# A change to a kernel

A Trainium2 kernel in raw Bass. Each change is traced through the code before it is run; then its result is given, and at the end why.

## The inputs

From the reference program:

~~~python
D_MODEL = 1024
BATCH = 1
SEQ = 512
DEPTH = 1
CHUNK = 64
QBLK = 128
N_HEADS_A = 4
HEAD_DIM_A = 64
V_DIM_A = 2 * HEAD_DIM_A
ATTN_WIDTH = N_HEADS_A * V_DIM_A
CONV_WIDTH = D_MODEL // 2
CONV_K = 31
N_REL_BUCKETS = 32
REL_MAX_DIST = 128
N_GROUPS = 8
EXPERTS_PER_GROUP = 8
N_EXPERTS = N_GROUPS * EXPERTS_PER_GROUP
TOP_K = 2
D_EXPERT = D_MODEL // 2
MOE_BLK = 128
EPS = 1e-6
Q_COLS = N_HEADS_A * 2 * HEAD_DIM_A
K_COLS = N_HEADS_A * 2 * HEAD_DIM_A
V_COLS = ATTN_WIDTH
GLU_COLS = 2 * CONV_WIDTH
GATE_COLS = 2 * D_MODEL
IN_COLS = Q_COLS + K_COLS + V_COLS + GLU_COLS + GATE_COLS
kernel_name = "hybrid_diffattn_conformer_hmoe_block"
_drawn_inputs = setup_inputs
def setup_inputs(seed: int = 0) -> dict:
    key = jax.random.key(seed)
    ks = jax.random.split(key, 26)
    def nrm(k, shape, scale):
        return jax.random.normal(k, shape, jnp.float32) * scale
    L, D = DEPTH, D_MODEL
    return {
        "x": nrm(ks[0], (BATCH, SEQ, D), 1.0),
        "w_in": nrm(ks[1], (L, D, IN_COLS), D ** -0.5),
        "lambda_q1": nrm(ks[2], (L, HEAD_DIM_A), 0.1),
        "lambda_k1": nrm(ks[3], (L, HEAD_DIM_A), 0.1),
        "lambda_q2": nrm(ks[4], (L, HEAD_DIM_A), 0.1),
        "lambda_k2": nrm(ks[5], (L, HEAD_DIM_A), 0.1),
        "g_subln": 1.0 + nrm(ks[6], (L, V_DIM_A), 0.02),
        "rel_bias": nrm(ks[7], (N_REL_BUCKETS, N_HEADS_A), 0.2),
        "w_attn_up": nrm(ks[8], (L, ATTN_WIDTH, D), ATTN_WIDTH ** -0.5),
        "w_dw": nrm(ks[9], (L, CONV_K, CONV_WIDTH), CONV_K ** -0.5),
        "b_dw": nrm(ks[10], (L, CONV_WIDTH), 0.02),
        "g_conv_ln": 1.0 + nrm(ks[11], (L, CONV_WIDTH), 0.02),
        "b_conv_ln": nrm(ks[12], (L, CONV_WIDTH), 0.02),
        "w_conv_pw2": nrm(ks[13], (L, CONV_WIDTH, D), CONV_WIDTH ** -0.5),
        "b_conv_pw2": nrm(ks[14], (L, D), 0.02),
        "w_out": nrm(ks[15], (L, D, D), D ** -0.5),
        "g_mix": 1.0 + nrm(ks[16], (L, D), 0.02),
        "g_ffn": 1.0 + nrm(ks[17], (L, D), 0.02),
        "w_router_group": nrm(ks[18], (L, D, N_GROUPS), D ** -0.5),
        "b_router_group": nrm(ks[19], (L, N_GROUPS), 0.01),
        "w_router_expert": nrm(ks[20], (L, D, N_EXPERTS), D ** -0.5),
        "b_router_expert": nrm(ks[21], (L, N_EXPERTS), 0.01),
        "w_exp_gate": nrm(ks[22], (L, N_EXPERTS, D, D_EXPERT), D ** -0.5),
        "w_exp_up": nrm(ks[23], (L, N_EXPERTS, D, D_EXPERT), D ** -0.5),
        "w_exp_down": nrm(ks[24], (L, N_EXPERTS, D_EXPERT, D), D_EXPERT ** -0.5),
        "g_final": 1.0 + nrm(ks[25], (D,), 0.02),
    }
def setup_inputs(seed=0):
    import zlib
    import numpy as np
    out = dict(_drawn_inputs(seed))
    spreads = {}
    factors = {'g_subln': 10.534,
     'g_conv_ln': 13.082,
     'b_conv_ln': 13.62,
     'b_conv_pw2': 10.194,
     'b_router_group': 25.118,
     'b_router_expert': 30.363,
     'g_final': 7.924,
     'lambda_k2': 2.728,
     'g_ffn': 5.582}
    for name, (base, spread) in spreads.items():
        noise = np.random.default_rng([zlib.crc32(name.encode()), seed]).standard_normal(out[name].shape)
        drawn = base * np.exp(spread * noise) if base else spread * noise
        out[name] = __import__('jax').numpy.asarray(drawn.astype(out[name].dtype))
    for name, factor in factors.items():
        out[name] = (out[name] * factor).astype(out[name].dtype)
    return out
~~~

## The kernel

This version passes the check below. Parts that the changes do not touch are left out, as marked.

~~~python
import math
from contextlib import ExitStack
import numpy as np
import concourse.bass as bass
from concourse import mybir
F32 = mybir.dt.float32
I32 = mybir.dt.int32
U32 = mybir.dt.uint32
F32R = mybir.dt.float32r
ALU = mybir.AluOpType
ACT = mybir.ActivationFunctionType
X = mybir.AxisListType.X
P = 128
SEQ, D = 512, 1024
T = SEQ // P
KD = D // P
CHUNK = 64
HEADS, HD, VD = 4, 64, 128
CW = 512
KC = CW // P
TAPS = 31
# ... lines 22 to 40 left out
VEC_ROWS = [("g_mix", KD), ("b_pw2", KD), ("b_dw", KC), ("g_ln", KC), ("b_ln", KC), ("g_sub", 1)]
VEC, NVEC = {}, 0
for _n, _r in VEC_ROWS:
    VEC[_n] = NVEC
# ... lines 45 to 82 left out
def plan():
    tiles = [("vec", 0)]
    tiles += [("xT", c) for c in range(KD)]
    tiles += GLU + [("strip", h) for h in range(HEADS)]
    tiles += [("q", m) for m in range(HEADS)] + [("k", m) for m in range(HEADS)]
    tiles += [("v", t) for t in range(T)]
    for m in range(2 * KD):
        tiles.append(("gate", m))
        if m == 5:
            tiles.append(("mean", 0))
        if m == 8:
            tiles.append(("var", 0))
    tiles += [("yc", 0), ("yc", 1)] + [("oT", h) for h in range(HEADS)]
# ... lines 96 to 121 left out
def conv_groups():
    done, groups = [0] * KC, []
# ... lines 124 to 130 left out
    for m in range(KC - 1):
        take(EARLY[m], m + 1)
    take(KC * TAPS - sum(EARLY), KC)
# ... lines 134 to 136 left out
def block_kernel(nc, a, out):
# ... lines 138 to 140 left out
    bias_dram = nc.dram_tensor("bias_rows", [HEADS, 5 * P], F32, kind="Internal").ap()
    with ExitStack() as ctx:
# ... lines 143 to 148 left out
        def ps(name, shape):
            return ctx.enter_context(nc.psum_tensor("ps_" + name, shape, F32))
# ... lines 151 to 161 left out
        scratch, scratch_r = overlaid("scratch", [P, 4096])
        work, work_r = overlaid("work", [P, WORK + 64])
        v_sb = work[:, 0:2048].rearrange("p (t n) -> p t n", n=CW)
        conv = work[:, 2048:4096].rearrange("p (c s) -> p c s", s=SEQ)
        strip = work[:, 4096:6144].rearrange("p (h s) -> p h s", s=SEQ)
        pad = work[:, 6144:6144 + KC * (SEQ + TAPS - 1)].rearrange("p (c s) -> p c s", s=SEQ + TAPS - 1)
# ... lines 168 to 171 left out
        taps_row = sb("taps_row", [TAPS, CW])
        rb_sb = sb("rb_sb", [BUCKETS, HEADS])
# ... lines 174 to 176 left out
        vec = sb("vec", [P, NVEC])
        taps = sb("taps", [P, KC, TAPS])
# ... lines 179 to 183 left out
        ring_r = ring_half_r[:, :, :, :].rearrange("p (r a) b c -> p r (a b) c", r=NRING)
        dense = dense_half[:, :, :, :].rearrange("p a b c -> p (a b c)")
        dense_r = dense_half_r[:, :, :, :].rearrange("p a b c -> p (a b c)")
        gates = dense[:, 0:16 * SEQ].rearrange("p (m s) -> p m s", s=SEQ)
        w_high = {name: ring_r[:, 2, :, :] for name in CHUNKS[:9]}
        w_high["v"] = dense_r[:, 8 * SEQ:16 * SEQ].rearrange("p (c n) -> p c n", n=NW)
        def high_of(n):
            at = (n % 4) * P
            return w_high[PIECES[n][0]][:, :, at:at + P]
        qT = dense[:, 16 * SEQ:20 * SEQ].rearrange("p (m s) -> p m s", s=SEQ)
        kT = dense[:, 20 * SEQ:24 * SEQ].rearrange("p (m s) -> p m s", s=SEQ)
        w_low = {name: ring_r[:, PLACE[name], :, :] for name in CHUNKS[:9]}
# ... lines 196 to 202 stand in the diff
        gates_r = dense_r[:, 0:16 * SEQ].rearrange("p (m s) -> p m s", s=SEQ)
        w_o1 = dense[:, 16 * SEQ:24 * SEQ].rearrange("p (c n) -> p c n", n=NW)
        w_o1_low = dense_r[:, 16 * SEQ:24 * SEQ].rearrange("p (c n) -> p c n", n=NW)
        u_hi = work_r[:, 4096:6144].rearrange("p (c s) -> p c s", s=SEQ)
        u_lo = work_r[:, 0:2048].rearrange("p (c s) -> p c s", s=SEQ)
        oT_hi, oT_lo = hT[:, 0:HEADS, :], hT[:, HEADS:2 * HEADS, :]
        wide_high = {"pw2": x_r[:, :, :], "up": scratch_r[:, :].rearrange("p (c n) -> p c n", c=KC)}
        wide_low = {name: ring_r[:, PLACE[name], :, :].rearrange("p (c h) n -> p c (h n)", c=KC) for name in ("pw2", "up")}
        def out_high(half, c, n=1):
            at = ((2048, 6144), (0, 4096))[half][c // 4] + c % 4 * NW
            return work_r[:, at:at + n * NW].rearrange("p (c n) -> p c n", n=NW)
# ... lines 214 to 218 left out
        onehot2 = scratch[:, 0:512].rearrange("p (t k s) -> p t k s", t=T, k=2)
        onehot = scratch[:, 512:768].rearrange("p (t s) -> p t s", t=T)
        rows_sb = scratch[:, 768:1280]
        hTb = scratch[:, 1280:1792].rearrange("p (c s) -> p c s", s=P)
        gsig = scratch[:, 2048:2304]
        act = scratch[:, 2304:2560]
        act_jf = act.rearrange("p (f j) -> p j f", j=2)
        actT = scratch[:, 2560:2816].rearrange("p (c s) -> p c s", s=P)
        y_sb = scratch[:, 2816:3840].rearrange("p (b s) -> p b s", b=2)
        g_fin = g_ffn
        def h2T(t):
            return scratch[:, t * D:(t + 1) * D].rearrange("p (c s) -> p c s", s=P)
# ... lines 231 to 246 left out
        hot_e, hot_sum = temp(2, T, NE), temp(T, NE)
        logits, sel, rank = temp(T, GROUPS + NE), temp(T, GROUPS, EPG), temp(T, NE)
        g_e, hot_g, hot_1, hot_2, le = (temp(T, EPG) for _ in range(5))
        gbest, code, m1, m2, d_e, gden, eden = (temp(T) for _ in range(7))
        eblk_b, table_m = temp(P, rows=NE), temp(MAXB, rows=NE)
        ecount, eblk, eend, ecmp = temp(1, rows=NE), temp(1, rows=NE), temp(1, rows=NE), temp(SEQ // BLK, rows=NE)
        over_64, extra = temp(T, AHEAD), temp(AHEAD)
        slot_of, crank, hot_c = temp(2 * T), temp(T, NE), temp(T, NE)
        ecap, erest, efirst, erest_b = temp(1, rows=NE), temp(1, rows=NE), temp(1, rows=NE), temp(P, rows=NE)
        cstart, over_c, starts_m = temp(NE), temp(T, AHEAD), temp(MAXB, rows=NE)
        first_slot, dest64, dblk, dpos = temp(NE), temp(2 * T), temp(2 * T), temp(2 * T)
        bank = [ps(f"proj{i}", [P, 512]) for i in range(NBANK)]
# ... lines 259 to 265 stand in the diff
        ps_y, ps_slots = ps_s[:, 0, :], ps_s[:, 1, :]
        in_const, in_const2, in_small, in_bcast = sem("in_const"), sem("in_const2"), sem("in_small"), sem("in_bcast")
        in_x = [sem(f"in_x{t}") for t in range(T)]
        in_ring = [sem(f"in_ring{i}") for i in range(NRING)]
        in_router = sem("in_router")
        bias_out, in_strip = sem("bias_out"), sem("in_strip")
        tile_done = sem("tile_done")
        bank_out = [sem(f"bank_out{i}") for i in range(NBANK)]
        link_v = sem("link_v")
        link_s = sem("link_s")
        x_sq, x_rms, xn_ready = sem("x_sq"), sem("x_rms"), sem("xn_ready")
        x_sq_s, table_set = sem("x_sq_s"), sem("table_set")
# ... lines 278 to 289 left out
        max_ready, exp_ready = sem("max_ready"), sem("exp_ready")
        a_ready, aT_done, aT_ready = sem("a_ready"), sem("aT_done"), sem("aT_ready")
        o_done, o_copied, o_sq = sem("o_done"), sem("o_copied"), sem("o_sq")
        o_mean, o_rms, on_ready = sem("o_mean"), sem("o_rms"), sem("on_ready")
        xc_ready, sq_ready = sem("xc_ready"), sem("sq_ready")
        ln_ready, u_ready = sem("ln_ready"), sem("u_ready")
# ... lines 296 to 311 left out
        y_free, y_ready, idx_ready = sem("y_free"), sem("y_ready"), sem("idx_ready")
        y_out = [sem(f"y_out{i}") for i in range(2)]
        listed = sem("listed")
        rest_ready, rest_done, starts_in, starts_done = sem("rest_ready"), sem("rest_done"), sem("starts_in"), sem("starts_done")
        hTs_ready = sem("hTs_ready")
        loop_v = sem("loop_v")
        in_gfin, in_y = sem("in_gfin"), [sem(f"in_y{t}") for t in range(T)]
        z_ready, z_sq, z_rms, fin_ready, out_done = sem("z_ready"), sem("z_sq"), sem("z_rms"), sem("fin_ready"), sem("out_done")
        col = [0]
        def cols(n):
            col[0] += n
            assert col[0] <= 512
# ... lines 324 to 330 stand in the diff
        wts = cols(2 * T)
        dest, cdest = cols(2 * T), cols(2 * T)
        small_i = sb("small_i", [P, MAXB], I32)
        count_i = sb("count_i", [1, 1], I32)
        start_i = sb("start_i", [1, MAXB], I32)
        slots = sb("slots", [P, MAXB])
        idx = sb("idx", [P, 2], U32)
        tick = sb("tick", [1, 3])
        osq_junk = sb("osq_junk", [P, 2, P])
        sq2 = sb("sq2", [P, 2, SEQ])
        ln = sb("ln", [P, SEQ])
        eps_col = small[:, 511:512]
        w_in = ap("w_in")[0].rearrange("(c p) n -> p c n", p=P)
        OQ, OK, OV, OG = 0, 512, 1024, 1536
        chunk_src = {
            "glu_b": w_in[:, :, OG + CW:OG + 2 * CW], "glu_a": w_in[:, :, OG:OG + CW],
            "q": w_in[:, :, OQ:OQ + NW], "k": w_in[:, :, OK:OK + NW], "v": w_in[:, :, OV:OV + NW],
        }
        for j in range(4):
            at = OG + 2 * CW + j * NW
# ... lines 351 to 359 left out
        def chunk(name):
            i = PLACE[name]
            if name in ("up", "pw2"):
                return ring[:, i, :, :].rearrange("p (c h) n -> p c (h n)", c=KC)
# ... lines 364 to 369 left out
        def copied(kind, m):
            return bank_out[AT[kind, m] % NBANK]
        def tile_out(eng, kind, m):
            eng.wait_ge(copied(kind, m), AT[kind, m] // NBANK + 1)
        def bank_of(kind, m):
            return bank[AT[kind, m] % NBANK]
        STEPS = HEADS * T
        block = ctx.enter_context(nc.Block())
        @block.sync
        def _(sp):
# ... lines 380 to 382 left out
            for name, rows in VEC_ROWS:
                src = {"g_mix": "g_mix", "b_pw2": "b_conv_pw2", "b_dw": "b_dw", "g_ln": "g_conv_ln",
                       "b_ln": "b_conv_ln", "g_sub": "g_subln"}[name]
# ... lines 386 to 415 left out
            def load_third(b, i, e, landed):
                dst = weights[:, place(b, 2 * i, 2), :, :]
                if i < 2:
                    sp.dma_start(dst.rearrange("p a c n -> p (a c n)"),
                                 (wg, wu)[i][e].rearrange("e p n -> (e p) n")).then_inc(landed[i], 16)
                else:
                    sp.dma_start(dst.rearrange("p a c n -> p a (c n)"),
                                 wd[e].rearrange("e p h n -> (e p) h n")).then_inc(landed[i], 16)
            sp.wait_ge(scores_done, STEPS)
# ... lines 425 to 452 left out
            for t in range(T):
                dst = dense[:, t * 2048:(t + 1) * 2048]
                sp.dma_start(dst, y_dram[4 * t * P:4 * (t + 1) * P, :].rearrange("(p r) n -> p (r n)", r=4))\
# ... lines 456 to 461 left out
        def _(pool):
# ... lines 463 to 478 left out
            for n in range(len(PIECES)):
                split(n)
                if n == 2:
                    pool.wait_ge(rb_ready, 2)
                    pool.dma_start(bias_dram, scratch[0:HEADS, 0:5 * P]).then_inc(bias_out, 16)
                if n == 3:
                    pool.wait_ge(bias_out, 16)
                    for h in range(HEADS):
# ... lines 487 to 490 left out
            def u_part(c):
                pool.wait_ge(u_high, c + 1)
                pool.tensor_tensor(u_lo[:, c, :], conv[:, c, :], u_hi[:, c, :].bitcast(F32), ALU.subtract).then_inc(u_low, 1)
# ... lines 494 to 503 left out
            pool.wait_ge(on_ready, STEPS)
            for c in range(KC):
# ... lines 506 to 545 left out
        def _(act_e):
            n_link = [0]
            def link(ins):
                n_link[0] += 1
                ins.then_inc(link_s, 1)
                act_e.wait_ge(link_s, n_link[0])
            act_e.dma_start(consts[:, 0:P], ap("consts")[:, 0:P]).then_inc(in_const, 16)
            act_e.wait_ge(eps_set, 1)
            act_e.activation(rms[:, 0:1], eps_col, ACT.Sqrt, bias=eps_col).then_inc(table_set, 1)
            act_e.wait_ge(table_set, 1)
            for t in range(T):
                if t % 2 == 0:
                    act_e.wait_ge(in_x[t + 1], 16)
                    act_e.activation(xn[:, t + 1, :], x[:, t + 1, :], ACT.Square, scale=D ** -0.5,
# ... lines 560 to 563 left out
                act_e.activation(rms[:, t:t + 1], ssq[:, t:t + 1], ACT.Sqrt, bias=eps_col).then_inc(x_rms, 1)
            def copy_bias():
                act_e.wait_ge(rb_done, 1)
                act_e.activation(scratch[0:HEADS, 0:512], ps_s[0:HEADS, 0, :], ACT.Copy).then_inc(rb_ready, 1)
                act_e.activation(scratch[0:HEADS, 512:640], ps_s[0:HEADS, 1, 0:P], ACT.Copy).then_inc(rb_ready, 1)
# ... lines 569 to 575 left out
            for c in range(KD):
                tile_ready(act_e, "xT", c)
                act_e.activation(hT[:, c, :], bank_of("xT", c)[:, :], ACT.Copy,
                                 scale=vec[:, VEC["g_mix"] + c:VEC["g_mix"] + c + 1]).then_inc(hT_high, 1)
# ... lines 580 to 586 left out
            for n, (name, m) in enumerate(GLU):
                if name == "glu_b":
                    tile_ready(act_e, "glu_b", m)
                    act_e.activation(sig_b[:, m, :], bank_of("glu_b", m)[:, :], ACT.Sigmoid)\
                        .then_inc(copied("glu_b", m), 1)
                high_part(4 + n)
            act_e.wait_ge(lam_sum, 2)
            act_e.activation(lam_e, lam_dot, ACT.Exp).then_inc(lam_exp, 1)
            for m in range(HEADS):
                tile_ready(act_e, "q", m)
                act_e.activation(qT[:, m, :], bank_of("q", m)[:, :], ACT.Copy, scale=HD ** -0.5)\
                    .then_inc(copied("q", m), 1)
                high_part(12 + m)
            for m in range(HEADS):
                tile_ready(act_e, "k", m)
                act_e.activation(kT[:, m, :], bank_of("k", m)[:, :], ACT.Copy).then_inc(copied("k", m), 1)
                for n in range(16, 20) if m == 0 else ():
                    high_part(n)
            for t in range(T):
                tile_ready(act_e, "v", t)
                act_e.activation(v_sb[:, t, :], bank_of("v", t)[:, :], ACT.Copy).then_inc(copied("v", t), 1)
                for n in range(20, 24) if t == 0 else ():
                    high_part(n)
            def exps(s):
                act_e.wait_ge(max_ready, s + 1)
# ... lines 612 to 618 stand in the diff
                act_e.wait_ge(aT_done, s + 1)
                if s >= 2:
                    act_e.wait_ge(o_done, s - 1)
                n = P * (s % T + 1)
                act_e.activation(aT[:, s % 2, 0:n], ps_t[:, 0:n], ACT.Copy).then_inc(aT_ready, 1)
            def keep_o(s):
                act_e.wait_ge(o_done, s + 1)
                act_e.activation(o_raw[:, s, :], ps_o[:, 0:P], ACT.Copy).then_inc(o_copied, 1)
                if s >= 2:
# ... lines 628 to 644 stand in the diff
                if s == 7:
                    for c in range(KC):
                        act_e.wait_ge(xc_ready, c + 1)
                        if c >= 2:
                            act_e.wait_ge(var_step, c - 1)
                        act_e.activation(sq2[:, c % 2, :], conv[:, c, :], ACT.Square, scale=CW ** -0.5)\
                            .then_inc(sq_ready, 1)
                if s == 9:
                    tile_ready(act_e, "var", 0)
                    act_e.activation(ln[:, :], bank_of("var", 0)[:, :], ACT.Sqrt, bias=eps_col)\
                        .then_inc(copied("var", 0), 1)
                if s >= 1:
                    keep_o(s - 1)
            act_e.wait_ge(o_mean, 1)
            act_e.activation(orms, osq, ACT.Sqrt, bias=eps_col).then_inc(o_rms, 1)
            def sigmoids(m):
                for g in (m + KD, m):
                    tile_out(act_e, "gate", g)
# ... lines 663 to 667 left out
            def out_high_part(q):
# ... lines 669 to 672 left out
                else:
                    chunk_ready(act_e, "o0")
                    act_e.wait_ge(u_low, KC)
                    tile_ready(act_e, "oT", HEADS - 1)
                act_e.activation(out_high(half, c, 2), out_weights(half)[:, c:c + 2, :], ACT.Copy).then_inc(out_w_high, 1)
            def merged_high(m):
                act_e.wait_ge(merged, m + 1)
                act_e.activation(gates_r[:, m + KD, :], bank_of("ya", m)[:, :], ACT.Copy).then_inc(m_high, 1)
            for c in range(KC):
                act_e.wait_ge(u_ready, c + 1)
                act_e.activation(u_hi[:, c, :], conv[:, c, :], ACT.Copy).then_inc(u_high, 1)
# ... lines 684 to 687 left out
            for h in range(HEADS):
                tile_ready(act_e, "oT", h)
                act_e.activation(oT_hi[:, h, :], bank_of("oT", h)[:, :], ACT.Copy, scale=gsub).then_inc(oT_high, 1)
# ... lines 691 to 707 left out
            def copy_h2T(t):
                tile_ready(act_e, "hT", 2 * t + 1)
                act_e.activation(h2T(t)[:, 4:8, :], bank_of("hT", 2 * t + 1)[:, :].rearrange("p (c s) -> p c s", s=P),
                                 ACT.Copy).then_inc(copied("hT", 2 * t + 1), 1)
            for t in range(T):
                tile_out(act_e, "out", 2 * t)
                tile_out(act_e, "out", 2 * t + 1)
                act_e.activation(h2[:, t, :], x[:, t, :], ACT.Square, scale=D ** -0.5,
                                 accum_out=ssq2[:, t:t + 1]).then_inc(x2_sq, 1)
                act_e.wait_ge(x2_sq, t + 1)
                act_e.activation(rms2[:, t:t + 1], ssq2[:, t:t + 1], ACT.Sqrt, bias=eps_col).then_inc(x2_rms, 1)
# ... lines 719 to 722 left out
            act_e.activation(g_e, g_e, ACT.Exp).then_inc(g_exp, 1)
            act_e.wait_ge(e_exp_in, 1)
            act_e.activation(d_e, d_e, ACT.Exp).then_inc(e_exp, 1)
            def block_scalar(b):
                act_e.wait_ge(gu_used, 2 * b + 2)
                act_e.activation(gsig, ps_gu[:, 0:256], ACT.Silu).then_inc(gsig_ready, 1)
# ... lines 729 to 742 left out
            for t in range(T):
                act_e.wait_ge(z_ready, t + 1)
                act_e.activation(h2[:, t, :], x[:, t, :], ACT.Square, scale=D ** -0.5,
                                 accum_out=ssq3[:, t:t + 1]).then_inc(z_sq, 1)
                act_e.wait_ge(z_sq, t + 1)
                act_e.activation(rms3[:, t:t + 1], ssq3[:, t:t + 1], ACT.Sqrt, bias=eps_col).then_inc(z_rms, 1)
        @block.vector
        def _(dve):
            n_link = [0]
            def link(ins):
                n_link[0] += 1
                ins.then_inc(link_v, 1)
                dve.wait_ge(link_v, n_link[0])
            dve.memset(small[:, 511:512], EPS).then_inc(eps_set, 1)
            def square_x(t):
                dve.wait_ge(in_x[t], 16)
                dve.tensor_tensor_reduce(out=xn[:, t, :], in0=x[:, t, :], in1=x[:, t, :], scale=1.0 / D, scalar=0.0,
                                         op0=ALU.mult, op1=ALU.add, accum_out=ssq[:, t:t + 1]).then_inc(x_sq, 1)
            def scale_x(t):
                dve.wait_ge(x_rms, t + 1)
                link(dve.reciprocal(rstd[:, t:t + 1], rms[:, t:t + 1]))
# ... lines 764 to 769 left out
            tile_ready(dve, "vec", 0)
            link(dve.tensor_copy(vec[:, :], bank_of("vec", 0)[:, 0:NVEC]))
            dve.tensor_scalar(gsub, vec[:, VEC["g_sub"]:VEC["g_sub"] + 1], 1.0 - LAM_INIT, None, ALU.mult)\
                .then_inc(vec_ready, 1)
            dve.tensor_copy(taps[:, :, :], bank_of("vec", 0)[:, P:P + KC * 32].rearrange("p (c k) -> p c k", k=32)[:, :, 0:TAPS])\
                .then_inc(copied("vec", 0), 1)
            for c in range(KD):
                dve.wait_ge(hT_high, c + 1)
                dve.scalar_tensor_tensor(out=hT_low[:, c, :], in0=bank_of("xT", c)[:, :],
                                         scalar=vec[:, VEC["g_mix"] + c:VEC["g_mix"] + c + 1], in1=hT[:, c, :].bitcast(F32),
                                         op0=ALU.mult, op1=ALU.subtract).then_inc(copied("xT", c), 1)
            dve.wait_ge(in_bcast, 64)
            for j in range(2):
                dve.tensor_tensor_reduce(out=lam_in[:, 2 * j, :], in0=lam_in[:, 2 * j, :], in1=lam_in[:, 2 * j + 1, :],
                                         scale=1.0, scalar=0.0, op0=ALU.mult, op1=ALU.add,
                                         accum_out=lam_dot[:, j:j + 1]).then_inc(lam_sum, 1)
            def conv_products(group):
                for k, c in group:
                    if k:
                        dst = conv[:, c, :] if k == TAPS - 1 else conv_sum[c]
                        dve.wait_ge(conv_step, CONV_AT[k - 1, c] + 1)
                        dve.scalar_tensor_tensor(out=dst, in0=pad[:, c, k:k + SEQ], scalar=taps[:, c, k:k + 1],
                                                 in1=conv_sum[c], op0=ALU.mult, op1=ALU.add).then_inc(conv_step, 1)
                    else:
                        tile_out(dve, "glu_a", c)
                        dve.tensor_scalar(conv_sum[c], pad[:, c, 0:SEQ], taps[:, c, 0:1],
                                          vec[:, VEC["b_dw"] + c:VEC["b_dw"] + c + 1], ALU.mult, ALU.add)\
# ... lines 797 to 799 left out
            for m in range(KC):
                tile_ready(dve, "glu_a", m)
                tile_out(dve, "glu_b", m)
                dve.tensor_tensor(pad[:, m, TAPS - 1:], bank_of("glu_a", m)[:, :], sig_b[:, m, :], ALU.mult)\
                    .then_inc(copied("glu_a", m), 1)
                if m < KC - 1:
                    conv_products(CONV[m])
            for h in range(HEADS):
                tile_ready(dve, "strip", h)
                dst = bank_of("strip", h)
                link(dve.tensor_copy(strip[:, h, 0:3 * P], dst[:, 0:3 * P]))
                dve.tensor_tensor(strip[:, h, 3 * P:4 * P], dst[:, 3 * P:4 * P], const("mask"), ALU.add)\
                    .then_inc(copied("strip", h), 1)
            dve.wait_ge(lam_exp, 1)
            link(dve.tensor_tensor(neg_lam, lam_e[:, 1:2], lam_e[:, 0:1], ALU.subtract))
            link(dve.tensor_scalar(neg_lam, neg_lam, -LAM_INIT, None, ALU.add))
            conv_products(CONV[KC - 1])
            for h in range(HEADS):
                tile_out(dve, "strip", h)
            def add_bias(s):
# ... lines 820 to 843 stand in the diff
                dve.wait_ge(o_sq, STEPS)
                link(dve.tensor_tensor(osq, osq, esum_rec, ALU.mult))
                dve.tensor_tensor(osq, osq, esum_rec, ALU.mult).then_inc(o_mean, 1)
                dve.wait_ge(o_rms, 1)
                link(dve.reciprocal(orstd, orms))
                link(dve.tensor_tensor(orstd, orstd, esum_rec, ALU.mult))
                dve.wait_ge(o_copied, STEPS)
                for s in range(STEPS):
                    dve.tensor_scalar(o_raw[:, s, :], o_raw[:, s, :], orstd[:, s:s + 1], None, ALU.mult)\
                        .then_inc(on_ready, 1)
            def copy_oT(h):
                dve.wait_ge(oT_high, h + 1)
                dve.scalar_tensor_tensor(out=oT_lo[:, h, :], in0=bank_of("oT", h)[:, :], scalar=gsub,
                                         in1=oT_hi[:, h, :].bitcast(F32), op0=ALU.mult, op1=ALU.subtract)\
                    .then_inc(copied("oT", h), 1)
            for s in range(STEPS):
                add_bias(s)
# ... lines 861 to 878 stand in the diff
                tile_ready(dve, "yc", m)
                dve.scalar_tensor_tensor(out=gates[:, m + KD, :], in0=bank_of("yc", m)[:, :],
                                         scalar=vec[:, VEC["b_pw2"] + m:VEC["b_pw2"] + m + 1],
                                         in1=gates[:, m + KD, :], op0=ALU.add, op1=ALU.mult).then_inc(copied("yc", m), 1)
            def gate_attn(m):
                dve.wait_ge(gate_ready, 2 * m + 2)
                tile_ready(dve, "ya", m)
                ya = bank_of("ya", m)[:, :]
                link(dve.tensor_tensor(ya, ya, gates[:, m, :], ALU.mult))
                tile_out(dve, "yc", m)
                dve.tensor_tensor(ya, ya, gates[:, m + KD, :], ALU.add).then_inc(merged, 1)
            def merged_low(m):
                dve.wait_ge(m_high, m + 1)
                dve.tensor_tensor(gates_r[:, m, :], bank_of("ya", m)[:, :], gates_r[:, m + KD, :].bitcast(F32), ALU.subtract)\
                    .then_inc(copied("ya", m), 1)
            gate_conv(0)
            gate_conv(1)
            for h in range(HEADS):
# ... lines 897 to 904 left out
            def copy_h2T(t):
                tile_ready(dve, "hT", 2 * t)
                dve.tensor_copy(h2T(t)[:, 0:4, :], bank_of("hT", 2 * t)[:, :].rearrange("p (c s) -> p c s", s=P))\
                    .then_inc(copied("hT", 2 * t), 1)
            dve.wait_ge(in_router, 16 * 5)
            for t in range(T):
                dve.wait_ge(in_x[t], 32)
                for half in range(2):
                    tile_ready(dve, "out", 2 * t + half)
                    xs = x[:, t, half * NW:(half + 1) * NW]
                    dve.tensor_tensor(xs, xs, bank_of("out", 2 * t + half)[:, :], ALU.add)\
                        .then_inc(copied("out", 2 * t + half), 1)
# ... lines 917 to 919 left out
                link(dve.reciprocal(rstd2[:, t:t + 1], rms2[:, t:t + 1]))
# ... lines 921 to 927 left out
            lg = ps_s[:, 0, 0:T * NR].rearrange("p (t n) -> p t n", n=NR)
            link(dve.tensor_tensor(logits, lg, b_r[:, :].unsqueeze(1).to_broadcast([P, T, NR]), ALU.add))
            def over(v, n):
                return v.unsqueeze(2).to_broadcast([P, v.shape[1], n])
            def first_max(values, best, code, hot):
                link(dve.tensor_reduce(best, values, X, ALU.max))
                link(dve.tensor_tensor(hot, values, over(best, EPG), ALU.is_equal))
                link(dve.scalar_tensor_tensor(out=hot, in0=hot, scalar=-float(EPG), in1=lane8, op0=ALU.mult, op1=ALU.add))
                link(dve.tensor_reduce(code, hot, X, ALU.min))
# ... lines 937 to 943 left out
            link(dve.tensor_reduce(le, sel.rearrange("p t g j -> p t j g"), X, ALU.add))
            first_max(le, m1, code, hot_1)
            link(dve.scalar_tensor_tensor(out=le, in0=hot_1, scalar=NEG, in1=le, op0=ALU.mult, op1=ALU.add))
# ... lines 947 to 951 left out
            dve.tensor_tensor(hot_sum, hot_e[:, 0], hot_e[:, 1], ALU.add).then_inc(hot_ready, 1)
            pos8 = const("pos").unsqueeze(1).to_broadcast([P, 2 * T, BLK])
            pos4 = const("pos").unsqueeze(1).to_broadcast([P, T, BLK])
            ranks = ps_o[:, 0:T * NE].rearrange("p (t e) -> p t e", t=T)
# ... lines 956 to 958 left out
            link(dve.tensor_reduce(eblk, ecmp, X, ALU.add))
# ... lines 960 to 965 left out
            link(dve.tensor_scalar(eend, ps_t[0:NE, 128:129], 0.0, None, ALU.add))
            dve.tensor_scalar(table_m, const("block", NE)[:, 0:MAXB], eend, None, ALU.is_ge).then_inc(table_in, 1)
            link(dve.tensor_scalar(count_i[0:1, 0:1], ps_t[0:1, 192:193], float(MINLOOP), None, ALU.max))
            link(dve.tensor_scalar(first_slot, ps_t[:, 64:64 + NE], float(BLK), float(AHEAD * BLK), ALU.mult, ALU.add))
            dve.wait_ge(table_done, 1)
            link(dve.tensor_scalar(small_i[0:1, :], ps_oT[0:1, 0:MAXB], float(NE - 1), None, ALU.min))
            dve.engine_nop().then_inc(listed, 1)
            link(dve.scalar_tensor_tensor(out=extra, in0=first_slot[:, 0:AHEAD], scalar=-float(BLK),
                                          in1=const("ahead_slot"), op0=ALU.add, op1=ALU.subtract))
# ... lines 975 to 978 left out
            link(dve.tensor_tensor(rank, ranks, first_slot.unsqueeze(1).to_broadcast([P, T, NE]), ALU.add))
            link(dve.tensor_tensor(rank[:, :, 0:AHEAD], rank[:, :, 0:AHEAD], over_64, ALU.add))
            for k in range(2):
                link(dve.tensor_tensor(hot_c, hot_e[:, k], rank, ALU.mult))
                link(dve.tensor_reduce(slot_of.rearrange("p (t k) -> p t k", k=2)[:, :, k], hot_c, X, ALU.add))
            dve.tensor_scalar(dest, slot_of, -float(BLK), None, ALU.add).then_inc(loop_v, 2)
            def sorted_places():
# ... lines 986 to 989 left out
                link(dve.tensor_copy(cstart, ps_oT[:, 0:NE]))
                link(dve.tensor_scalar(cstart[:, 0:AHEAD], cstart[:, 0:AHEAD], -float(BLK) - STATIC, None, ALU.add))
                link(dve.tensor_scalar(over_c, ranks[:, :, 0:AHEAD], float(BLK), STATIC, ALU.is_ge, ALU.mult))
                link(dve.tensor_tensor(crank, ranks, cstart.unsqueeze(1).to_broadcast([P, T, NE]), ALU.add))
                link(dve.tensor_tensor(crank[:, :, 0:AHEAD], crank[:, :, 0:AHEAD], over_c, ALU.add))
                for k in range(2):
                    link(dve.tensor_tensor(hot_c, hot_e[:, k], crank, ALU.mult))
                    ins = dve.tensor_reduce(cdest.rearrange("p (t k) -> p t k", k=2)[:, :, k], hot_c, X, ALU.add)
# ... lines 998 to 1009 left out
            def prepare_slots():
# ... lines 1011 to 1013 left out
                link(dve.tensor_reduce(dblk, ge, X, ALU.add))
                link(dve.scalar_tensor_tensor(out=dpos, in0=dblk, scalar=-float(BLK), in1=slot_of,
                                              op0=ALU.mult, op1=ALU.add))
                link(dve.tensor_scalar(dpos, dpos, float(BLK), None, ALU.add))
# ... lines 1018 to 1021 left out
            def take_slots():
                dve.wait_ge(slots_done, 1)
                link(dve.tensor_scalar(slots[:, :], ps_slots[:, 0:MAXB], 0.0, FAR, ALU.is_equal, ALU.mult))
                link(dve.scalar_tensor_tensor(out=slots[:, :], in0=ps_slots[:, 0:MAXB], scalar=const("half"),
                                              in1=slots[:, :], op0=ALU.add, op1=ALU.add))
            def weigh_choices():
                dve.wait_ge(g_exp, 1)
                link(dve.tensor_reduce(gden, g_e, X, ALU.add))
                dve.wait_ge(e_exp, 1)
                link(dve.tensor_scalar(eden, d_e, 1.0, None, ALU.add))
                link(dve.tensor_tensor(eden, eden, gden, ALU.mult))
                w_tk = wts.rearrange("p (t k) -> p t k", k=2)
                link(dve.reciprocal(w_tk[:, :, 0], eden))
                link(dve.tensor_tensor(w_tk[:, :, 1], w_tk[:, :, 0], d_e, ALU.mult))
            hot_k = onehot2.rearrange("p t k s -> p (t k) s")
            def block_onehot():
# ... lines 1038 to 1040 left out
                dve.tensor_tensor(onehot, onehot2[:, :, 0, :], onehot2[:, :, 1, :], ALU.add).then_inc(hot_b, 1)
            def next_onehot(before, after):
# ... lines 1043 to 1045 left out
                dve.tensor_scalar(cdest, cdest, -float(BLK), None, ALU.add).then_inc(loop_v, 1)
                dve.tensor_tensor(onehot, onehot2[:, :, 0, :], onehot2[:, :, 1, :], ALU.add).then_inc(hot_b, 1)
# ... lines 1048 to 1110 left out
            def add_experts(t):
                dve.wait_ge(in_y[t], 16)
                for k in range(2):
                    ins = dve.scalar_tensor_tensor(out=x[:, t, :], in0=yb[:, t, k, :], scalar=wts[:, 2 * t + k:2 * t + k + 1],
                                                   in1=x[:, t, :], op0=ALU.mult, op1=ALU.add)
# ... lines 1116 to 1119 left out
            def final_norm(t):
                dve.wait_ge(z_rms, t + 1)
                link(dve.reciprocal(rstd3[:, t:t + 1], rms3[:, t:t + 1]))
# ... lines 1123 to 1132 left out
        def _(pe):
# ... lines 1134 to 1139 left out
            def columns(kind, m, name, j, src):
                dst = open_tile(kind, m)
                w = chunk(name)
                k = src.shape[1]
                for c in range(k):
                    last = mm(dst[:, :], w[:, c, j * P:(j + 1) * P], src[:, c, :], start=c == 0, stop=c == k - 1)
                last.then_inc(tile_done, 1)
            def split_columns(kind, m, n):
                dst = open_tile(kind, m)
# ... lines 1149 to 1155 left out
                for i, (w, rows) in enumerate(passes):
                    if n == 0 and i == 1:
                        pe.wait_ge(w_split, 1)
                    for c in range(KD):
                        if n == 0 and i == 0:
                            pe.wait_ge(hT_high, c + 1)
                        if n == 0 and i == 2:
                            tile_out(pe, "xT", c)
                        last = mm(dst[:, :], w[:, c, :], rows[:, c, :],
# ... lines 1165 to 1168 left out
            dst = open_tile("vec", 0)
            pe.transpose(dst[:, 0:NVEC], rows29[:, :], ident[0:NVEC, 0:NVEC])
            for c in range(KC):
                last = pe.transpose(dst[:, P + 32 * c:P + 32 * c + TAPS], taps_row[:, c * P:(c + 1) * P],
                                    ident[0:TAPS, 0:TAPS])
            last.then_inc(tile_done, 1)
            def bias_rows():
                pe.wait_ge(in_const2, 16)
                at, w = CONST["bucket"]
                mm(ps_s[0:HEADS, 0, :], rb_sb[:, :], consts[0:BUCKETS, at:at + SEQ], start=True, stop=True)
                mm(ps_s[0:HEADS, 1, 0:P], rb_sb[:, :], consts[0:BUCKETS, at + SEQ:at + w], start=True, stop=True)\
# ... lines 1180 to 1187 left out
            for c in range(2, KD):
                dst = open_tile("xT", c)
                for t in range(T):
                    last = pe.transpose(dst[:, t * P:(t + 1) * P], xn[:, t, c * P:(c + 1) * P], ident)
# ... lines 1192 to 1196 left out
            pe.wait_ge(in_strip, 16 * HEADS)
            for h in range(HEADS):
                dst = open_tile("strip", h)
                mm(dst[:, :], const("flip"), strip[:, h, :], start=True, stop=True).then_inc(tile_done, 1)
            for name in ("q", "k"):
                for m in range(KC):
                    split_columns(name, m, PIECES.index((name, m)))
            pe.wait_ge(w_split, PIECES.index(("v", 3)) + 1)
            for t in range(T):
                dst = open_tile("v", t)
                for i, (rows, w) in enumerate([(hT, w_high["v"]), (hT, w_low["v"]), (hT_low, w_high["v"])]):
                    for c in range(KD):
                        last = mm(dst[:, :], rows[:, c, t * P:(t + 1) * P], w[:, c, :],
                                  start=i + c == 0, stop=i == 2 and c == KD - 1)
                last.then_inc(tile_done, 1)
            def scores(s):
                h, i = s // T, s % T
# ... lines 1214 to 1220 stand in the diff
                for m in range(2):
                    last = mm(ps_s[:, m, 0:n], qT[m * HD:(m + 1) * HD, h, i * P:(i + 1) * P],
                              kT[m * HD:(m + 1) * HD, h, 0:n], start=True, stop=True)
                last.then_inc(scores_done, 1)
            def transpose_a(s):
                pe.wait_ge(a_ready, s + 1)
                if s:
                    pe.wait_ge(aT_ready, s)
                for j in range(s % T + 1):
                    last = pe.transpose(ps_t[:, j * P:(j + 1) * P], a_sb[:, s % 2, j * P:(j + 1) * P], ident)
                last.then_inc(aT_done, 1)
            def products(s):
# ... lines 1233 to 1236 left out
                for j in range(i + 1):
                    tile_out(pe, "v", j)
                    last = mm(ps_o[:, 0:P], aT[:, s % 2, j * P:(j + 1) * P],
                              v_sb[:, j, h * VD:(h + 1) * VD], start=j == 0, stop=j == i)
                last.then_inc(o_done, 1)
            for s in range(STEPS + 1):
                if s >= 1:
                    transpose_a(s - 1)
                if s < STEPS:
                    scores(s)
                    split_columns("gate", s, PIECES.index((f"g{s // 4}", s % 4)))
                if s == 5:
                    dst = open_tile("mean", 0)
                    for c in range(KC):
                        last = mm(dst[:, :], const("ones"), conv[:, c, :], start=c == 0, stop=c == KC - 1)
                    last.then_inc(tile_done, 1)
                if s == 8:
                    dst = open_tile("var", 0)
                    for c in range(KC):
                        pe.wait_ge(sq_ready, c + 1)
                        last = mm(dst[:, :], const("ones"), sq2[:, c % 2, :], start=c == 0, stop=c == KC - 1)
                        if c < KC - 1:
# ... lines 1259 to 1262 left out
            pe.wait_ge(u_ready, KC)
            chunk_ready(pe, "pw2")
            columns("yc", 0, "pw2", 0, conv)
            columns("yc", 1, "pw2", 1, conv)
            for h in range(HEADS):
                dst = open_tile("oT", h)
                pe.wait_ge(on_ready, T * (h + 1))
                for i in range(T):
                    last = pe.transpose(dst[:, i * P:(i + 1) * P], o_raw[:, T * h + i, :], ident)
                last.then_inc(tile_done, 1)
            def split_wide(kind, m, name, j, rows_high, rows_low, high, low, n, low_rows, n_rows):
                dst = open_tile(kind, m)
                at = slice(j * P, (j + 1) * P)
                pe.wait_ge(high, n)
                for c in range(KC):
                    mm(dst[:, :], wide_high[name][:, c, at], rows_high[:, c, :], start=c == 0, stop=False)
                pe.wait_ge(low, n)
                for c in range(KC):
                    mm(dst[:, :], wide_low[name][:, c, at], rows_high[:, c, :], start=False, stop=False)
                pe.wait_ge(low_rows, n_rows)
                for c in range(KC):
                    last = mm(dst[:, :], wide_high[name][:, c, at], rows_low[:, c, :], start=False, stop=c == KC - 1)
                last.then_inc(tile_done, 1)
            pe.wait_ge(u_high, KC)
            for m in range(KD):
                if m < KD - 2:
                    split_wide("yc", m + 2, "pw2", m + 2, u_hi, u_lo, pw2_high, pw2_low, m + 1, u_low, KC)
                if m == 0:
                    for h in range(HEADS):
                        tile_out(pe, "oT", h)
                split_wide("ya", m, "up", m, oT_hi, oT_lo, up_high, up_low, m + 1, oT_high, HEADS)
            NR = GROUPS + NE
            def transpose_h2(t):
                pe.wait_ge(h2_ready, t + 1)
                for half in range(2):
                    dst = open_tile("hT", 2 * t + half)
                    for c in range(4):
                        last = pe.transpose(dst[:, c * P:(c + 1) * P], h2[:, t, (4 * half + c) * P:(4 * half + c + 1) * P],
                                            ident)
                    last.then_inc(tile_done, 1)
            def router(t):
                tile_out(pe, "hT", 2 * t)
                tile_out(pe, "hT", 2 * t + 1)
                for c in range(KD):
                    last = mm(ps_s[:, 0, t * NR:(t + 1) * NR], h2T(t)[:, c, :], w_r[:, c, :], start=c == 0, stop=c == KD - 1)
                if t == T - 1:
                    last.then_inc(logits_done, 1)
            def out_tile(t, half):
                dst = open_tile("out", 2 * t + half)
                rows = slice(t * P, (t + 1) * P)
                pe.wait_ge(out_w_high, 4 * half + 4)
                for c in range(KD):
                    if t + half == 0:
                        pe.wait_ge(m_high, c + 1)
                    mm(dst[:, :], gates_r[:, KD + c, rows], out_high(half, c)[:, 0, :], start=c == 0, stop=False)
                pe.wait_ge(out_w_low, 4 * half + 4)
                for c in range(KD):
                    mm(dst[:, :], gates_r[:, KD + c, rows], out_low(half)[:, c, :], start=False, stop=False)
                for c in range(KD):
                    if t + half == 0:
                        tile_out(pe, "ya", c)
                    last = mm(dst[:, :], gates_r[:, c, rows], out_high(half, c)[:, 0, :], start=False, stop=c == KD - 1)
# ... lines 1325 to 1337 left out
            for _ in range(KEEP_BUSY):
                mm(ps_s[:, 1, 0:2 * P], ident, consts[:, 0:2 * P], start=True, stop=True)
# ... lines 1340 to 1343 left out
            mm(ps_o[:, 0:T * NE], before, hot_sum.rearrange("p t e -> p (t e)"), start=True, stop=False)
            for u in range(T - 1):
                last = mm(ps_o[:, (u + 1) * NE:T * NE].rearrange("p (t e) -> p t e", e=NE), ones,
# ... lines 1347 to 1354 left out
            mm(ps_oT[0:1, 0:MAXB], ones[0:NE, 0:1], table_m, start=True, stop=True).then_inc(table_done, 1)
# ... lines 1356 to 1375 left out
            def rest_of_experts():
                pe.wait_ge(rest_ready, 1)
                mm(ps_oT[:, 0:NE], erest_b, before[0:NE, 0:NE], start=True, stop=True).then_inc(rest_done, 1)
# ... lines 1379 to 1503 left out
~~~

## The check

Each version is built for the chip and then run in the instruction-level simulator with its race detector on. The run must end, and the outputs must be finite and agree with the reference within bounds. A version can fail by a data race, a semaphore race, a deadlock, NaN or inf, wrong values, a read of memory that it has not written, or a refusal by the build. The simulator fills memory that was never written with NaN and refuses most reads of bytes that still belong to an earlier tile.

## Change 1, to the kernel above

~~~diff
--- before.py
+++ after.py
@@ -196,7 +196,7 @@
         hT_low = x_r[:, :, :].rearrange("p t d -> p (t d)").rearrange("p (c s) -> p c s", s=SEQ)
         xn = dense[:, 0:T * D].rearrange("p (t d) -> p t d", t=T)
         sig_b = scratch[:, 0:2048].rearrange("p (m s) -> p m s", s=SEQ)
-        s_sb = scratch[:, 0:2048].rearrange("p (b m s) -> p b m s", b=2, m=2)
+        e_sb = scratch[:, 0:1024].rearrange("p (b s) -> p b s", b=2)
         a_sb = scratch[:, 2048:3072].rearrange("p (b s) -> p b s", b=2)
         aT = scratch[:, 3072:4096].rearrange("p (b s) -> p b s", b=2)
         o_raw = work[:, 6144:6144 + HEADS * T * VD].rearrange("p (s v) -> p s v", v=VD)
@@ -259,7 +259,9 @@
         ps_s = ps("scores", [P, 2, 512])
         ps_t = ps("aT", [P, 512])
         ps_o = ps("o", [P, 512])
-        ps_oT = ps("oT", [P, P])
+        ps_oT = ps("oT", [P, 512])
+        esum, eratio_ps = ps_o[:, P:P + 2 * HEADS * T], ps_o[:, 2 * P:2 * P + 2]
+        ln_rstd = ps_oT
         conv_sum = [ps_s[:, 0, :], ps_s[:, 1, :], ps_t[:, :], ps_o[:, :]]
         ps_gu, ps_rows, ps_hTb = bank
         ps_actT = ps_t
@@ -324,7 +326,7 @@
             return small[:, col[0] - n:col[0]]
         ssq, rms, rstd = cols(T), cols(T), cols(T)
         lam_dot, lam_e, neg_lam, gsub = cols(2), cols(2), cols(1), cols(1)
-        nmax, esum, eratio = cols(4), cols(2 * HEADS * T), cols(2)
+        nmax, eratio = cols(4), cols(2)
         osq, orms, orstd, esum_rec = cols(HEADS * T), cols(HEADS * T), cols(HEADS * T), cols(HEADS * T)
         ssq2, rms2, rstd2 = cols(T), cols(T), cols(T)
         ssq3, rms3, rstd3 = cols(T), cols(T), cols(T)
@@ -612,7 +614,8 @@
                 n = P * (s % T + 1)
                 for m in range(2):
                     j = 2 * (s % 2) + m
-                    act_e.activation(s_sb[:, s % 2, m, 0:n], s_sb[:, s % 2, m, 0:n], ACT.Exp,
+                    dst = ps_s[:, 1, 0:n] if m else e_sb[:, s % 2, 0:n]
+                    act_e.activation(dst, ps_s[:, m, 0:n], ACT.Exp,
                                      bias=nmax[:, j:j + 1], accum_out=esum[:, 2 * s + m:2 * s + m + 1])\
                         .then_inc(exp_ready, 1)
             def copy_aT(s):
@@ -628,17 +631,21 @@
                     act_e.wait_ge(o_sq, s - 1)
                 act_e.activation(osq_junk[:, s % 2, :], ps_o[:, 0:P], ACT.Square,
                                  scale=VD ** -0.5, accum_out=osq[:, s:s + 1]).then_inc(o_sq, 1)
+            def silu(c):
+                act_e.wait_ge(ln_ready, c + 1)
+                act_e.activation(conv[:, c, :], conv[:, c, :], ACT.Silu,
+                                 scale=vec[:, VEC["g_ln"] + c:VEC["g_ln"] + c + 1],
+                                 bias=vec[:, VEC["b_ln"] + c:VEC["b_ln"] + c + 1]).then_inc(u_ready, 1)
             for s in range(STEPS + 1):
                 if s >= 1:
                     copy_aT(s - 1)
                 if s < STEPS:
                     exps(s)
                 if s == STEPS - 1:
-                    for c in range(KC):
-                        act_e.wait_ge(ln_ready, c + 1)
-                        act_e.activation(conv[:, c, :], conv[:, c, :], ACT.Silu,
-                                         scale=vec[:, VEC["g_ln"] + c:VEC["g_ln"] + c + 1],
-                                         bias=vec[:, VEC["b_ln"] + c:VEC["b_ln"] + c + 1]).then_inc(u_ready, 1)
+                    silu(0)
+                if s == STEPS:
+                    for c in range(1, KC):
+                        silu(c)
                 if s < STEPS:
                     tile_ready(act_e, "gate", s)
                     act_e.activation(gates[:, s, :], bank_of("gate", s)[:, :], ACT.Copy).then_inc(copied("gate", s), 1)
@@ -820,24 +827,22 @@
                 h, i = s // T, s % T
                 n = P * (i + 1)
                 dve.wait_ge(scores_done, s + 1)
-                if s >= 2:
-                    dve.wait_ge(a_ready, s - 1)
                 link(dve.tensor_tensor(
-                    s_sb[:, s % 2, :, 0:n], ps_s[:, :, 0:n],
+                    ps_s[:, :, 0:n], ps_s[:, :, 0:n],
                     strip[:, h, SEQ - n:SEQ].unsqueeze(1).to_broadcast([P, 2, n]), ALU.add))
-                dve.tensor_reduce(nmax[:, 2 * (s % 2):2 * (s % 2) + 2], s_sb[:, s % 2, :, 0:n], X, ALU.max, negate=True)\
+                dve.tensor_reduce(nmax[:, 2 * (s % 2):2 * (s % 2) + 2], ps_s[:, :, 0:n], X, ALU.max, negate=True)\
                     .then_inc(max_ready, 1)
             def combine(s):
                 n = P * (s % T + 1)
                 b = s % 2
                 dve.wait_ge(exp_ready, 2 * s + 2)
-                link(dve.reciprocal(eratio[:, b:b + 1], esum[:, 2 * s + 1:2 * s + 2]))
-                link(dve.scalar_tensor_tensor(out=eratio[:, b:b + 1], in0=eratio[:, b:b + 1], scalar=esum[:, 2 * s:2 * s + 1],
+                link(dve.reciprocal(eratio_ps[:, b:b + 1], esum[:, 2 * s + 1:2 * s + 2]))
+                link(dve.scalar_tensor_tensor(out=eratio[:, b:b + 1], in0=eratio_ps[:, b:b + 1], scalar=esum[:, 2 * s:2 * s + 1],
                                               in1=neg_lam, op0=ALU.mult, op1=ALU.mult))
                 if s >= 2:
                     dve.wait_ge(aT_done, s - 1)
-                dve.scalar_tensor_tensor(out=a_sb[:, b, 0:n], in0=s_sb[:, b, 1, 0:n], scalar=eratio[:, b:b + 1],
-                                         in1=s_sb[:, b, 0, 0:n], op0=ALU.mult, op1=ALU.add).then_inc(a_ready, 1)
+                dve.scalar_tensor_tensor(out=a_sb[:, b, 0:n], in0=ps_s[:, 1, 0:n], scalar=eratio[:, b:b + 1],
+                                         in1=e_sb[:, b, 0:n], op0=ALU.mult, op1=ALU.add).then_inc(a_ready, 1)
             def norm_o():
                 dve.wait_ge(exp_ready, 2 * STEPS)
                 link(dve.reciprocal(esum_rec, esum.rearrange("p (s m) -> p s m", m=2)[:, :, 0]))
@@ -861,18 +866,18 @@
                 combine(s)
                 if s == 6:
                     tile_ready(dve, "mean", 0)
-                    dve.tensor_scalar(ln[:, :], bank_of("mean", 0)[:, :], -1.0 / CW, None, ALU.mult)\
-                        .then_inc(copied("mean", 0), 1)
-                    tile_out(dve, "mean", 0)
                     for c in range(KC):
-                        dve.tensor_tensor(conv[:, c, :], conv[:, c, :], ln[:, :], ALU.add).then_inc(xc_ready, 1)
+                        dve.scalar_tensor_tensor(out=conv[:, c, :], in0=bank_of("mean", 0)[:, :], scalar=-1.0 / CW,
+                                                 in1=conv[:, c, :], op0=ALU.mult, op1=ALU.add).then_inc(xc_ready, 1)
+                    dve.wait_ge(xc_ready, KC)
+                    dve.engine_nop().then_inc(copied("mean", 0), 1)
                 if s == 10:
                     tile_out(dve, "var", 0)
-                    link(dve.reciprocal(ln[:, :], ln[:, :]))
+                    link(dve.reciprocal(ln_rstd[:, :], ln[:, :]))
                 if 10 <= s < 10 + KC:
                     c = s - 10
                     dve.wait_ge(sq_ready, c + 1)
-                    dve.tensor_tensor(conv[:, c, :], conv[:, c, :], ln[:, :], ALU.mult).then_inc(ln_ready, 1)
+                    dve.tensor_tensor(conv[:, c, :], conv[:, c, :], ln_rstd[:, :], ALU.mult).then_inc(ln_ready, 1)
             norm_o()
             def gate_conv(m):
                 dve.wait_ge(gate_ready, 2 * m + 1)
@@ -1214,7 +1219,7 @@
                 tile_out(pe, "q", h)
                 tile_out(pe, "k", h)
                 if s:
-                    pe.wait_ge(max_ready, s)
+                    pe.wait_ge(a_ready, s)
                 else:
                     pe.wait_ge(conv_step, KC * TAPS)
                 n = P * (i + 1)
~~~

### Trace

1. Hunks in order.
 - `s_sb` (scratch 0:2048) is replaced by `e_sb` (scratch 0:1024, two slots of 512).
 - `ps_oT` grows from [P, P] to [P, 512]. `esum` becomes `ps_o[:, 128:160]`, `eratio_ps` becomes `ps_o[:, 256:258]`, and `ln_rstd` names `ps_oT`.
 - The SBUF `esum` columns go.
 - `exps` reads `ps_s`. It writes m=0 to `e_sb` and m=1 back to `ps_s[:, 1]`, with `accum_out` in `ps_o`.
 - `silu(0)` stays at s=15; `silu(1..3)` moves to s=16.
 - `add_bias` works in place in `ps_s`, and its `a_ready` wait goes.
 - `combine` uses `eratio_ps`, `esum`, `ps_s[:, 1]` and `e_sb`.
 - The mean step reads its bank directly, and an `engine_nop` releases the bank. The reciprocal goes to `ln_rstd`.
 - `scores(s)` waits `a_ready >= s` in place of `max_ready >= s`.

2. PSUM space. `ps_gu, ps_rows, ps_hTb = bank` gives three banks. `ps_s` takes two, and `ps_t`, `ps_o` and `ps_oT` take one each. The sum is 3+2+1+1+1 = 8 banks of 2048 B = 16384 B, exactly the partition. The visible allocations fit.

3. Operand rules. The Trainium skill's PSUM page allows a VectorE instruction one tensor input from PSUM and does not count pointer scalars.
 - `add_bias` has `ps_s` plus the SBUF strip.
 - The ratio has in0 `eratio_ps`, pointer scalar `esum`, and in1 `neg_lam` in SBUF.
 - The final combine has `ps_s[:, 1]` plus `e_sb`. The mean has its bank plus `conv`, and the scaling has `conv` plus `ln_rstd`.
 - All PSUM writes are fp32.
 Each instruction has one PSUM tensor, so all are legal.

4. Does `ps_s` survive until its last reader? At s=0, `scores(0)` waits `conv_step >= KC * TAPS`, so the conv sums in `ps_s`, `ps_t` and `ps_o` are finished. `scores_done` 1 lets DVE add in place; `link` orders the reduce; `max_ready` 1 lets ACT run both exps; `exp_ready` 2 lets `combine(0)` read `ps_s[:, 1]`; `a_ready` becomes 1. At s=1, PE waits `a_ready >= 1` before overwriting. At s=7 the value is 7, at s=15 it is 15. The changed wait covers the DVE read and, through `exp_ready`, both ACT reads. It closes.

5. Does the new wait deadlock? DVE issues `add_bias(s)` then `combine(s)`. `combine(s)` needs `exp_ready` 2s+2, so ACT must pass `copy_aT(s-1)`, which needs `aT_done` s from `transpose_a(s-1)`. PE issues that before `scores(s)`, and it already waits `a_ready >= s`. The second wait on the same value adds no edge, so there is no cycle among the printed waits.

6. Reuse of `e_sb`. `exps(2)` writes slot 0, last read by `combine(0)`. `exps(2)` needs `max_ready` 3, hence `scores(2)`, hence `a_ready` 2, so `combine(0)` and `combine(1)` are complete. `sig_b` shares these bytes at s=0. Its readers increment `copied("glu_a", m)`, and the first conv product of each c waits `tile_out(dve, "glu_a", c)`, all before `conv_step` reaches 124. `nmax` is likewise ordered.

7. Mean and variance. At s=6 four instructions read the mean bank and increment `xc_ready`. DVE waits for 4 and then the nop increments `copied("mean", 0)`, so release follows the reads. `sq_ready >= c + 1` comes before each conv overwrite. At s=10 `tile_out(dve, "var", 0)` covers the ACT write of `ln`, and `link` covers `ln_rstd`. No printed line of the attention loop gives `ps_oT` another user.

8. Silu. `ln_ready` reaches 4 at DVE s=13. At ACT s=15 and s=16 the waits for 1 to 4 are met without later PE work. PE waits `u_ready >= KC` only after its loop, by which time all its work for ACT s=16 is issued. No cycle.

9. Data in `ps_o`. Does `products` destroy `esum`? It writes columns 0:128 with `start=j == 0`. The skill says such a matmul clears the bank's written bits, not its data, and ACT writes ignore those bits. Columns 128:160 and 256:258 keep their values, and each is written before `combine` or `norm_o` reads it. The values are sound if accesses do not collide.

10. Are accesses to the bank of `ps_o` ordered between engines? It is one 2 KiB bank on all four quadrants. The PSUM page requires guarding by bank × quadrant, not by address, and reports that disjoint columns collide too. Before the change only `products` and `keep_o` used it during the attention loop. Now three engines do.

11. PE against ACT, s=1. PE issues `transpose_a(0)`, `scores(1)`, the gate columns, and at some point `products(0)` into `ps_o[:, 0:128]`. The exact place and extra waits of `products` are left out, but its output feeds `o_done` 1. ACT issues `copy_aT(0)`, then `exps(1)`, whose accumulator outputs go to `ps_o[:, 130:132]` once `max_ready` is 2. `exps(1)` waits for no `o_done`; `copy_aT` asks for `o_done` only from s=2, at `s - 1`, which is an older step. Nothing printed makes `exps(1)` wait for `products(0)`.

12. ACT against DVE, all lines printed. On ACT at step s, `exps(s)` is followed by the gate copy and then `keep_o(s - 1)`, which reads `ps_o[:, 0:128]` twice after `o_done >= s`. On DVE, `exp_ready >= 2s + 2` releases `combine(s)`: it reads `esum` in `ps_o`, writes `eratio_ps` in `ps_o`, and reads both again. At s=8, `combine(8)` needs `exp_ready` 18 and `keep_o(7)` needs `o_done` 8. `keep_o(7)` waits for nothing from `combine(8)`, and `combine(8)` waits for nothing from `keep_o(7)`. The `link` calls order only DVE with itself. The pair `combine(8)` and `keep_o(7)` stays open.

13. The last trip repeats it. `norm_o` waits `exp_ready` 32 and reads all even `esum` columns, while `products(15)` and `keep_o(15)` still use the bank. The `o_sq >= STEPS` wait comes after that reciprocal. The byte ranges are disjoint, so an address-only check would see no overlap; the bank rule is what is broken.

14. Weighing. Space, operand legality, the new handshake, `e_sb`, `ln_rstd` and the moved silu close. The open fault is the bank of `ps_o`, shared by `products`, the exp accumulators, `keep_o`, `combine` and `norm_o`, with nothing printed that orders some pairs of them. The forecast is a race reported as a PSUM bank conflict on `ps_o` in the early attention steps. The doubt is whether overlap is judged per bank or per byte; by bytes alone the version would run with right values.

Verdict before the run: it fails with a data race (chance of passing: 45 in 100).

### Result

The version failed with a data race.

~~~text
PsumBankConflict: PSUM bank conflict (core 0): Activation WRITE(ps_o) and the earlier PE WRITE(ps_o) both use PSUM bank 6, partitions 0-31, and nothing orders them: the earlier instruction is PE instruction #577 and engine Activation is only synchronized with PE instructions through #552.
Prior Instruction I-2788 :  PE Matmult wait:S[bank_out2]>=10 out=[dt.float32@ps_o_set:[[512, 128], [1, 128]]] in=[dt.float32@sb_work_set:[[8832, 128], [1, 128]], dt.float32@sb_scratch_set+3072:[[4096, 128], [1, 128]]] start_tensor_calc=True stop_tensor_calc=True tile_size=(128, 128) tile_position=(0, 0)  update:S[o_done]++1
Current Instruction I-626 : ACT Activation wait:S[max_ready]>=2 out=[dt.float32@sb_scratch_set+512:[[4096, 128], [1, 256]], dt.float32@ps_o_set+130:[[512, 128], [1, 1]]] in=[dt.float32@ps_scores_set:[[1024, 128], [1, 256]], dt.float32@sb_small_set+20:[[512, 128], [1, 1]], 1, 0] func=ActivationFunctionType.Exp  update:S[exp_ready]++1
~~~

## Trying a fix

Step 11 found this: `exps(1)`, waiting for `max_ready` 2, writes `esum` at `ps_o` column 130, while the PE matmul that raises `o_done` (#577) writes columns 0:128 of bank 6. Activation knows PE only through #552. `eratio_ps` shares that bank (step 12), so both return to `small`.

~~~diff
--- before.py
+++ after.py
@@ -261,5 +261,4 @@
         ps_o = ps("o", [P, 512])
         ps_oT = ps("oT", [P, 512])
-        esum, eratio_ps = ps_o[:, P:P + 2 * HEADS * T], ps_o[:, 2 * P:2 * P + 2]
         ln_rstd = ps_oT
         conv_sum = [ps_s[:, 0, :], ps_s[:, 1, :], ps_t[:, :], ps_o[:, :]]
@@ -327,5 +326,5 @@
         ssq, rms, rstd = cols(T), cols(T), cols(T)
         lam_dot, lam_e, neg_lam, gsub = cols(2), cols(2), cols(1), cols(1)
-        nmax, eratio = cols(4), cols(2)
+        nmax, esum, eratio = cols(4), cols(2 * HEADS * T), cols(2)
         osq, orms, orstd, esum_rec = cols(HEADS * T), cols(HEADS * T), cols(HEADS * T), cols(HEADS * T)
         ssq2, rms2, rstd2 = cols(T), cols(T), cols(T)
@@ -837,6 +836,6 @@
                 b = s % 2
                 dve.wait_ge(exp_ready, 2 * s + 2)
-                link(dve.reciprocal(eratio_ps[:, b:b + 1], esum[:, 2 * s + 1:2 * s + 2]))
-                link(dve.scalar_tensor_tensor(out=eratio[:, b:b + 1], in0=eratio_ps[:, b:b + 1], scalar=esum[:, 2 * s:2 * s + 1],
+                link(dve.reciprocal(eratio[:, b:b + 1], esum[:, 2 * s + 1:2 * s + 2]))
+                link(dve.scalar_tensor_tensor(out=eratio[:, b:b + 1], in0=eratio[:, b:b + 1], scalar=esum[:, 2 * s:2 * s + 1],
                                               in1=neg_lam, op0=ALU.mult, op1=ALU.mult))
                 if s >= 2:
~~~

During attention `ps_o` is again used only by `products` and `keep_o`, as in the passing kernel. `small` holds the same columns as there, so its 512 limit holds. The in-place scores, `e_sb` and `ln_rstd` stay. Their printed accesses are ordered by `scores_done`, `max_ready`, `exp_ready` and `a_ready`. The remaining risk is a second conflict, hidden by the first, in left-out lines that use `ps_oT` or scratch; a pass is the likelier outcome. Chance of passing: 85 in 100.

The patched version passed the check.

The run confirms the cure: the reported pair no longer shares a bank, and no fault showed behind it. The patched version was not run on a chip. The patch adds no wait. It gives up one part of the change, the exp sums and the reciprocal's result in PSUM; the in-place scores, `e_sb` and `ln_rstd` stay. No run tested the `eratio_ps` hunk alone, so the need for it rests on step 12. Keeping the sums in PSUM and ordering the engines by added waits was not tried. The try named four semaphores for all that stays. They do not order `ln_rstd`: its printed accesses are all on VectorE, and `link` orders the reciprocal before the reads.

## Why change 1 failed

The deciding rule is in the message and in the Trainium skill's PSUM page: guard by bank × quadrant, not by address. Before the change the exp sums lay in `small`, so no exp or `combine` touched the bank of `ps_o` during the attention loop, and these lines needed no wait against `products`.

A chip would be harmed if the accesses coincide: the page measured `PSUM_COLLISION` even at disjoint columns, with ACT writes mostly dropped (this kernel on a chip: not run).

The trace in hindsight. The forecast of the trace was right, and step 11 decided it. Step 11 leaned on the left-out body and call place of `products`; the message settles that no order exists. The clashes of steps 12 and 13, `combine` against `keep_o` and `norm_o` against `products(15)` and `keep_o(15)`, were not reported, since the run stopped earlier. The patched version has neither, because `esum` and the reciprocal's result are in SBUF. The closing remark of step 14 that "by bytes alone the version would run with right values" was not put to a run. The patch leaves `e_sb`, the in-place `ps_s` work, the mean nop, `ln_rstd` and the moved silu in place, and the patched version passed.

To carry over. When a small statistic or accumulator output moves from SBUF into spare columns of a PSUM bank, list every engine that uses the bank on the same 32-partition quadrants and find what orders each pair of accesses from two engines, since disjoint columns give no protection.
